# A change to a kernel

A Trainium2 kernel in Tile. Each change is traced through the code before it is run; then its result is given, and at the end why.

## The inputs

From the reference program:

~~~python
D_MODEL = 1024
BATCH = 1
SEQ = 512
DEPTH = 2
MEM_LEN = 256
BRANCH_WIDTH = D_MODEL // 2
N_BRANCH = 4
RWKV_HEAD_DIM = 64
RWKV_HEADS = BRANCH_WIDTH // RWKV_HEAD_DIM
RWKV_LORA = 64
RWKV_GN_EPS = 64e-5
MLA_NOPE = 64
MLA_ROPE = 32
MLA_V = 64
MLA_HEADS = BRANCH_WIDTH // MLA_V
MLA_Q_LORA = 3 * D_MODEL // 8
MLA_KV_LORA = D_MODEL // 4
ROPE_THETA = 10000.0
Q_BLOCK = 128
CONV_KERNEL = 31
XATTN_HEADS = 4
XATTN_HEAD_DIM = BRANCH_WIDTH // XATTN_HEADS
DEEPNORM_ALPHA = (2.0 * DEPTH) ** 0.25
DEEPNORM_BETA = (8.0 * DEPTH) ** -0.25
LN_EPS = 1e-5
RMS_EPS = 1e-6
MASK_VALUE = -1e30
RWKV_SHIFT_COLS = 3 * BRANCH_WIDTH + 2 * RWKV_LORA
SPLIT_SIZES = (
    RWKV_SHIFT_COLS, BRANCH_WIDTH,
    MLA_Q_LORA, MLA_KV_LORA, MLA_ROPE, BRANCH_WIDTH,
    2 * BRANCH_WIDTH, BRANCH_WIDTH,
    BRANCH_WIDTH, BRANCH_WIDTH,
    N_BRANCH * D_MODEL,
)
SPLIT_POINTS = tuple(int(s) for s in np.cumsum(SPLIT_SIZES)[:-1])
IN_COLS = int(sum(SPLIT_SIZES))
~~~

The reference program's inputs, by name, type and shape:

~~~text
x: float32 [1, 512, 1024]
mem: float32 [1, 256, 1024]
positions: int32 [1, 512]
w_in: float32 [2, 1024, 10016]
b_gate: float32 [2, 4, 1024]
rwkv_mu: float32 [2, 1664]
rwkv_w0: float32 [2, 512]
rwkv_w2: float32 [2, 64, 512]
rwkv_a0: float32 [2, 512]
rwkv_a2: float32 [2, 64, 512]
rwkv_k_k: float32 [2, 512]
rwkv_k_a: float32 [2, 512]
rwkv_r_k: float32 [2, 8, 64]
rwkv_lnx_g: float32 [2, 512]
rwkv_lnx_b: float32 [2, 512]
mla_q_norm: float32 [2, 384]
mla_w_uq: float32 [2, 384, 768]
mla_kv_norm: float32 [2, 256]
mla_w_ukv: float32 [2, 256, 1024]
conv_w: float32 [2, 31, 512]
conv_b: float32 [2, 512]
conv_ln_g: float32 [2, 512]
conv_ln_b: float32 [2, 512]
xattn_w_mem_kv: float32 [2, 1024, 1024]
w_o_branch: float32 [2, 4, 512, 1024]
w_out: float32 [2, 1024, 1024]
ln_g: float32 [2, 1024]
ln_b: float32 [2, 1024]
~~~

## The kernel

This version passes the check below. Parts that the changes do not touch are left out, as marked.

~~~python
import math
from contextlib import ExitStack
import numpy as np
import concourse.bass as bass
import concourse.tile as tile
from concourse import mybir
from concourse._compat import with_exitstack
F32 = mybir.dt.float32
F32R = mybir.dt.float32r
BF16 = mybir.dt.bfloat16
I32 = mybir.dt.int32
U8 = mybir.dt.uint8
# ... lines 13 to 15 left out
PSUM = bass.MemoryType.PSUM
# ... lines 17 to 43 left out
_CPARTS = [
    ("ident", 128), ("bones2", 2), ("rn", 8), ("mstr", 64),
    ("minc", 64), ("moff", 64), ("m16", 16), ("bm", 4), ("id2", 128),
# ... lines 47 to 54 left out
class Plan:
# ... lines 56 to 69 left out
        self.slots = {}
# ... lines 71 to 105 left out
    def _step(self, task):
# ... lines 107 to 113 left out
        if cond in ("pe", "small"):
            task[0] += self.lat("", "PE")
    def run(self, stream):
        blocked, over, last = None, False, 0.0
        while True:
# ... lines 119 to 127 left out
            due = min((x for x in self.tasks if not callable(x[2])),
                      key=lambda x: max(x[0], wait) if x[2] == "small" else x[0], default=None)
            at = due and (max(due[0], wait) if due[2] == "small" else due[0])
            if blocked == "pe" or callable(blocked) and blocked() or isinstance(blocked, float) and blocked <= now:
                blocked = None
            if due is not None and at <= now:
                self._step(due)
# ... lines 135 to 140 left out
            else:
                times = [due[0]] if due is not None else []
# ... lines 143 to 153 left out
    def due(self, *aps):
        self.t = max(self.t, *(self.done.get(a.tensor.name, (0.0, ""))[0] for a in aps))
# ... lines 156 to 161 left out
        self.plan, self.eng, self.key = plan, eng, key
# ... lines 163 to 189 left out
class Space:
    def __init__(self, plan, pool, bufs):
        self.plan, self.pool, self.bufs, self.live = plan, pool, bufs, 0
    def take(self, shape, name, n=1, how="pe"):
        while self.live > self.bufs - n:
            yield lambda: self.live <= self.bufs - n
        self.live += n
        ts = [self.tile(shape, F32, "ps", name + "x" * i) for i in range(n)]
        self.plan.due(*ts)
        yield how
        return ts
    def free(self, n=1):
        self.live -= n
    def tile(self, shape, dt, tag, name, bufs=None):
        t = self.pool.tile(shape, dt, tag=tag, name=name, **({} if bufs is None else {"bufs": bufs}))
# ... lines 205 to 207 left out
def trunk_kernel(ctx: ExitStack, tc: tile.TileContext, A, out, dbg=None):
    nc = tc.nc
    plan = Plan(tc.keep_in_program_order)
    V, S, G = Engine(plan, nc.vector, "DVE"), Engine(plan, nc.scalar, "ACT"), Engine(plan, nc.gpsimd, "POOL")
    def MM(o, lhsT, rhs, start, stop, four=False):
        n = 1
        for d in rhs.shape[1:]:
            n *= d
        k, m = lhsT.shape[0], lhsT.shape[-1]
        plan.shape(64 if k <= 64 else 128, 64 if m <= 64 else 128)
        if max(k, m) <= 64:
            c = max(0.42 * n + 1.0, 29.0) if four else max(0.83 * n + 12.0, 59.0)
        elif rhs.dtype != F32 or n < 16:
            c = max(0.4167 * n + 13.0, 109.0) * (2 if rhs.dtype == F32 else 1)
        elif m <= 64:
            c = 0.83 * n + 3.0
        else:
            c = 1.667 * n + 5.0
        plan.op("PE", c, _names(o), _names(lhsT, rhs))
        plan.keep(nc.tensor.matmul(o, lhsT, rhs, start=start, stop=stop))
# ... lines 228 to 238 left out
        return Space(plan, ctx.enter_context(tc.tile_pool(bufs=bufs, **k)), bufs)
    cp = pool(1, name="cp")
    xp = pool(8, name="xp")
    wp = pool(WH, name="wp")
# ... lines 243 to 246 left out
    pa = pool(2, name="pa", space=PSUM)
# ... lines 248 to 255 left out
        pg.bufs = bufs
# ... lines 257 to 259 left out
    def st(name, cols, bufs=8, dt=F32):
# ... lines 261 to 265 left out
    def cc(n):
        return cst[:, CCOL[n][0]:CCOL[n][1]]
    ident, bones2 = cc("ident"), cc("bones2")
    reset = cp.tile([128, 256], BF16, tag="reset", name="reset")
    G.memset(reset, 1.0)
    G.memset(reset[:, 0:256:64], 0.0)
    warm = pp.tile([128, 512], F32, tag="pp", name="warm")
    for i in range(18):
        MM(warm[:, 0:256], reset[:, 0:128], reset, start=True, stop=True)
# ... lines 275 to 279 left out
    G.memset(zero, 0.0)
    mhalf = cp.tile([128, 8], F32, tag="mhalf", name="mhalf")
    G.memset(mhalf, -0.5)
    tsh = cp.tile([128, 512], F32, tag="tsh", name="tsh")
    G.memset(tsh[:, 0:1], 0.0)
    hpads = [cp.tile([128, 542], F32, tag=f"hpad{i}", name=f"hpad{i}") for i in range(2)]
    for t in hpads:
        G.memset(t[:, 0:30], 0.0)
# ... lines 288 to 300 left out
    def params(l):
        prm = cp.tile([128, NP], F32, tag="prm", name=f"prm{l}", bufs=2)
        DMA(prm, A["prm"][l])
        plan.due(prm)
        yield
        h = prm[:, PCOL["w0"]:]
        V.tensor_scalar(out=h, in0=h, scalar1=0.5, scalar2=None, op0=ALU.mult)
        g = PCOL["cln_g"]
        hp = cp.tile([128, 8], F32, tag="hprm", name=f"hprm{l}", bufs=2)
        V.tensor_scalar(out=hp, in0=prm[:, g:g + 8], scalar1=0.5, scalar2=None, op0=ALU.mult)
        om = cp.tile([128, 17], F32, tag="om", name=f"om{l}", bufs=2)
        V.tensor_scalar(out=om[:, 0:13], in0=prm[:, 0:13], scalar1=-1.0, scalar2=1.0, op0=ALU.mult, op1=ALU.add)
        ka = PCOL["k_a"]
        V.tensor_scalar(out=om[:, 13:17], in0=prm[:, ka:ka + 4], scalar1=-1.0, scalar2=1.0, op0=ALU.mult, op1=ALU.add)
# ... lines 315 to 318 left out
    def rotary(pi, invf):
# ... lines 320 to 322 left out
        V.tensor_tensor(
            out=ang.rearrange("p (a b) -> p a b", a=4),
            in0=pf.unsqueeze(2).to_broadcast([128, 4, 16]),
            in1=invf.unsqueeze(1).to_broadcast([128, 4, 16]), op=ALU.mult)
        magic = 1.5 * 2.0 ** 23
        V.tensor_scalar(out=n, in0=ang, scalar1=1.0 / (2.0 * math.pi), scalar2=magic, op0=ALU.mult, op1=ALU.add)
        V.tensor_scalar(out=n, in0=n, scalar1=magic, scalar2=None, op0=ALU.subtract)
        rest = 2.0 * math.pi
        for p in (6.0, 0.28125, 15.0 / 8192.0, 27.0 / 2 ** 18, None):
            piece = rest if p is None else p
            rest -= piece
            V.scalar_tensor_tensor(out=ang, in0=n, scalar=-piece, in1=ang, op0=ALU.mult, op1=ALU.add)
            yield
        V.tensor_scalar(out=ang, in0=ang, scalar1=3.1415925, scalar2=-3.1415925, op0=ALU.min, op1=ALU.max)
        S.activation(sin.rearrange("p a b -> p (a b)"), ang, AF.Sin)
        V.scalar_tensor_tensor(out=n, in0=ang, scalar=-1.0, in1=ang, op0=ALU.mult, op1=ALU.max)
        V.tensor_scalar(out=n, in0=n, scalar1=-1.0, scalar2=math.pi / 2, op0=ALU.mult, op1=ALU.add)
# ... lines 340 to 344 left out
        V.tensor_tensor(out=dst_l, in0=src, in1=dst_h.bitcast(F32), op=ALU.subtract)
    wlive = {"raw": 0, "hl": {}}
    x0 = []
    def weights(name, src, parts, last=False):
        wlive["raw"] += 1
        cols = sum(parts)
        raw = wp.tile([128, 1024], F32, tag="wr", name=name, bufs=WR)[:, 0:cols]
# ... lines 352 to 361 left out
        def run():
            e = 0
            if last:
                for i, (w, c) in enumerate(zip(ws, parts)):
# ... lines 366 to 382 left out
        def half(i, c):
# ... lines 384 to 389 left out
        if name in ("w0", "w1"):
            for i, c in enumerate(parts):
                plan.spawn(half(i, c), plan.done[f"w0{i}" if first else raw.tensor.name][0])
# ... lines 393 to 401 left out
    def mm3(o, lh, ll, rh, rl, first, last):
        MM(o, lh, rl, start=first, stop=False)
        MM(o, lh, rh, start=False, stop=False)
        MM(o, ll, rh, start=False, stop=last)
# ... lines 406 to 412 left out
        ps = pp.tile([128, cols], F32, tag="pp", name="ps_" + name)
# ... lines 414 to 424 left out
    def wide(get, ps, lhs, wait=None):
# ... lines 426 to 451 left out
    def rstd_of(dst, src, scale, eps):
        n = src.shape[-1]
        if isinstance(scale, float):
            G.tensor_scalar(out=dst, in0=src, scalar1=scale, scalar2=eps, op0=ALU.mult, op1=ALU.add)
        else:
            G.tensor_tensor(out=dst, in0=src, in1=scale, op=ALU.mult)
            G.tensor_scalar(out=dst, in0=dst, scalar1=1.0, scalar2=eps, op0=ALU.mult, op1=ALU.add)
        G.tensor_tensor(out=dst, in0=dst, in1=mhalf[:, 0:n], op=ALU.pow)
    HALF = [slice(0, 64), slice(64, 128)]
# ... lines 461 to 469 left out
        return Space(plan, phase[0].enter_context(tc.tile_pool(name=name, bufs=1, reuse_waits="tile")), 1)
    def close_phase():
        phase[0].close()
    def memory_items(l):
        ms = []
        res = {}
        def load(pool):
# ... lines 477 to 483 left out
            for i, (h, lo) in enumerate(hl):
                plan.due(raws[i])
# ... lines 486 to 499 left out
        def values(get):
            if l:
                ps = yield from pg.take([128, 512], f"pmv{l}", 2)
            else:
                ps = [pp.tile([128, 512], F32, tag="pp", name=f"pmv0_{l}")]
                ps += yield from pa.take([128, 512], f"pmv1_{l}")
            yield from wide(get, ps, lambda k, b: [x[:, 128 * b:128 * b + 128] for x in ms[k]])
            def after():
# ... lines 508 to 511 left out
                if l == 0:
                    pa.free()
# ... lines 514 to 519 left out
    def layer_items(l):
        items = []
        L = {}
# ... lines 523 to 532 left out
        def ch_item(i, name, after, ready=None, picked=None):
# ... lines 534 to 542 left out
        def begin(get):
            if l == 0:
# ... lines 545 to 552 left out
                def splits():
                    for k in range(8):
                        plan.due(x0[k])
# ... lines 556 to 569 left out
        def begin_rwkv(get):
# ... lines 571 to 577 left out
            for h in range(2):
                for half in HALF:
                    DMA(raws[h][half], A["w2a2"][l, HALF[h]])
            def parts():
                for h in range(2):
                    plan.due(raws[h])
# ... lines 584 to 586 left out
        def mix(i, ps, dst):
            S.activation(tsh[:, 1:512], ps[:, 0:511], AF.Copy, scale=pr("mu", i))
            V.scalar_tensor_tensor(out=dst, in0=ps, scalar=PRM[l][2][:, i:i + 1], in1=tsh, op0=ALU.mult, op1=ALU.add)
        def wlal(ps):
# ... lines 591 to 593 left out
            for h in range(2):
                m = L["lora"][h][2]
                S.copy(m[HALF[h]], x[HALF[h]])
                V.tensor_tensor(out=m[HALF[1 - h]], in0=x[HALF[h]], in1=m.bitcast(F32)[HALF[h]], op=ALU.subtract)
        state = [None] * 4
        L["yr"] = [None] * 4
        L["units"] = L["chains"] = L["mids"] = L["subs"] = L["read"] = L["fronts"] = L["backs"] = L["ends"] = 0
        quads = [(cp, c2, h) for cp in range(2) for c2 in range(2) for h in range(2)]
        SUB = range(2)
        def chunks(ap):
            return ap.rearrange("p (a b) w -> p b a w", b=2)
        def by2(ap):
            return ap.rearrange("p (a b) w -> p a b w", a=2)
        def both(ap):
            return ap.rearrange("p s (c w) -> p (s c) w", w=64)
        def rwkv_unit(j0, hf, rkv):
            t = f"_{l}_{j0}_{hf}"
            un = j0 + hf
            cs = slice(256 * hf, 256 * hf + 256)
            rr, kr, vr = ([x[n][:, cs] for x in rkv] for n in "rkv")
            js = list(enumerate((j0, j0 + 1)))
            om = PRM[l][2]
            bm = cc("bm")
            def rk(tag, shape, name=None, dt=F32, bufs=1):
                return L["rp"].tile([128] + shape, dt, tag=tag, name=(name or tag) + t, bufs=bufs)
            yield lambda: L["mids"] == un
            th, ta = rk("s0", [2, 256], "th"), rk("s1", [2, 256], "ta")
            for s, j in js:
                z, = yield from pa.take([128, 2, 256], f"zw{s}" + t)
                for i, (h, lo, x) in enumerate(L["lora"]):
                    MM(z[:, i, :], h[:, 128 * j:128 * j + 128], x[:, cs], start=True, stop=False)
                    MM(z[:, i, :], lo[:, 128 * j:128 * j + 128], x[:, cs], start=False, stop=True)
# ... lines 626 to 628 left out
                pa.free()
            S.activation(th, th, AF.Copy, scale=KAPPA, bias=KAPPA)
            yield
            cum, kk, sq = rk("s2", [2, 256], "cum"), rk("s3", [2, 256], "kk"), rk("s5", [2, 256], "sq")
            for s, j in js:
                V.tensor_tensor_scan(out=cum[:, s], data0=reset, data1=th[:, s], initial=0.0, op0=ALU.mult, op1=ALU.add)
# ... lines 635 to 637 left out
            D = rk("M", [8, 65], "D")
            G.memset(D[:, :, 0:1], 1.0)
            S.activation(D[:, :, 1:65], both(cum), AF.Exp, scale=-1.0)
            dl = rk("dl", [8, 1], bufs=2)
            S.copy(dl, D[:, :, 64:65])
            E = rk("s0", [2, 256], "E")
            S.activation(E, cum, AF.Exp)
            bt, kt, w = rk("bt", [2, 256]), rk("kt", [2, 256]), rk("s4", [2, 256], "w")
            V.scalar_tensor_tensor(out=bt, in0=ta, scalar=1.0, in1=kk, op0=ALU.add, op1=ALU.mult)
# ... lines 647 to 650 left out
            AR = rk("AR", [2, 4, 2, 64])
            V.scalar_tensor_tensor(out=AR.rearrange("p s c m w -> p (s c) m w")[:, :, 0, :], in0=both(kk), scalar=-1.0, in1=D[:, :, 0:64], op0=ALU.mult, op1=ALU.mult)
            for s in SUB:
                V.tensor_tensor(out=AR[:, s, :, 1, :], in0=rr[s].rearrange("p (c w) -> p c w", c=4), in1=D[:, 4 * s:4 * s + 4, 1:65], op=ALU.mult)
            yield
            for s in SUB:
# ... lines 657 to 659 left out
            g0, g1 = yield from pg.take([128, 2, 512], "g" + t, 2, "small")
            for s in SUB:
                for cp, c2, h in quads:
                    c = 2 * cp + c2
                    MM(g0[HALF[c2], h, 128 * s + 64 * cp:128 * s + 64 * cp + 64], bt[HALF[h], s, 64 * c:64 * c + 64], AR[HALF[h], s, c, 0], start=True, stop=True, four=True)
            for s in SUB:
                for cp, c2, h in quads:
                    c = 2 * cp + c2
                    MM(g0[HALF[c2], h, 256 + 2 * s + cp:257 + 2 * s + cp], sq[HALF[h], s, 64 * c:64 * c + 64], bones2[HALF[h], h:h + 1], start=True, stop=True, four=True)
            gvs = [g1[:, :, 256 * s:256 * s + 256].rearrange("p h (a w) -> p h a w", a=2) for s in SUB]
            for s in SUB:
                for cp, c2, h in quads:
                    c = 2 * cp + c2
                    MM(gvs[s][HALF[c2], h, cp], kt[HALF[h], s, 64 * c:64 * c + 64], AR[HALF[h], s, c].rearrange("p m w -> p (m w)"), start=True, stop=True, four=True)
            yield
            s1, rn = st("s1" + t, 8), rk("rn", [2, 4], bufs=2)
# ... lines 676 to 679 left out
            M = rk("M", [8, 65]).rearrange("p c w -> p (c w)")[:, 0:512].rearrange("p (s c w) -> p s c w", s=2, c=4)
            gm = g0[:, :, 0:256].rearrange("p h (s c w) -> p s h c w", s=2, c=2)
            for cp in range(2):
                V.tensor_tensor(out=M.rearrange("p s (a b) w -> p s a b w", b=2)[:, :, :, cp], in0=gm[:, :, ::-1, 1] if cp else gm[:, :, :, 0],
                                in1=rn[:, :, cp:4:2].unsqueeze(3).to_broadcast([128, 2, 2, 64]), op=ALU.mult)
            pg.free()
            M8 = M.rearrange("p s c w -> p (s c) w")
            Mc = rk("zc", [8, 16], "Mc")
            V.tensor_scalar(out=Mc, in0=M8[:, :, 0:16], scalar1=bm[:, 0:1], scalar2=None, op0=ALU.mult)
            for b in range(1, 4):
                V.scalar_tensor_tensor(out=Mc, in0=M8[:, :, 16 * b:16 * b + 16], scalar=bm[:, b:b + 1], in1=Mc, op0=ALU.mult, op1=ALU.add)
            V.tensor_tensor(out=Mc, in0=Mc, in1=cc("m16").unsqueeze(1).to_broadcast([128, 8, 16]), op=ALU.mult)
            d1, d2 = scr[un % 2]
            W, ZT, tmp = L["blk"]
            zt = []
            def substitution():
                plan.due(Mc)
                yield
                DMA(d1.rearrange("(c p t) -> p c t", c=8, t=16), Mc)
                plan.due(d1)
# ... lines 700 to 702 left out
                plan.due(W)
                yield
                zz = ZT[:, 0]
                G.tensor_scalar(out=zz, in0=W, scalar1=1.0, scalar2=0.0, op0=ALU.mult, op1=ALU.add)
                G.memset(zz.rearrange("p a b -> p (a b)")[:, 0:256:17], 1.0)
                for q in range(1, 15):
                    n = 15 - q
                    o = tmp[:, 0:q * n].rearrange("p (a b) -> p a b", a=q)
                    G.tensor_tensor(out=o, in0=zz[:, 0:q, q:q + 1].to_broadcast([64, q, n]),
                                    in1=W[:, q:q + 1, q + 1:16].to_broadcast([64, q, n]), op=ALU.mult)
                    G.tensor_tensor(out=zz[:, 0:q, q + 1:16], in0=zz[:, 0:q, q + 1:16], in1=o, op=ALU.add)
                    if q % 2:
                        yield
                G.tensor_scalar(out=ZT[:, 1], in0=zz.rearrange("p a b -> p b a"), scalar1=1.0, scalar2=0.0, op0=ALU.mult, op1=ALU.add)
                plan.due(ZT)
                yield
                DMA(d2.rearrange("(z q e) -> q z e", z=2, q=64), ZT.rearrange("p z a b -> p z (a b)"))
                plan.due(d2)
# ... lines 721 to 725 left out
                for s in SUB:
                    for h in range(2):
                        DMA(zc[HALF[h], 4 * s:4 * s + 4], d4[s, h])
# ... lines 729 to 732 left out
            NQ = [rk(f"s{2 + s}", [4, 2, 64], f"NQ{s}") for s in SUB]
            mask = cst[:, CCOL["mstr"][0]:CCOL["minc"][1]]
            for s in SUB:
                yield "slack"
                V.tensor_tensor(out=NQ[s].rearrange("p (h a) m w -> p h a (m w)", h=2), in0=gvs[s],
                                in1=mask.unsqueeze(1).unsqueeze(1).to_broadcast([128, 2, 2, 128]), op=ALU.mult)
            pg.free()
            rbh, rbl = rk("s0", [2, 256], "rbh", F32R), rk("s1", [2, 256], "rbl", F32R)
# ... lines 741 to 745 left out
            V.tensor_tensor(out=M8, in0=M8, in1=cc("moff").unsqueeze(1).to_broadcast([128, 8, 64]), op=ALU.mult)
# ... lines 747 to 749 left out
            bo, = yield from pa.take([128, 512], "bo" + t)
            MM(bo, bones, rbl.rearrange("p s w -> p (s w)"), start=True, stop=False)
            MM(bo, bones, rbh.rearrange("p s w -> p (s w)"), start=False, stop=True)
# ... lines 753 to 758 left out
            pa.free()
            BP = [rk(f"s{s}", [4, 128], f"BP{s}") for s in SUB]
            def tokens(n, src, dst):
                ps, = yield from pa.take([128, 512], f"tk{n}" + t)
                for s in SUB:
                    for cp in range(2):
                        TR(ps[:, 256 * s + 128 * cp:256 * s + 128 * cp + 128], src[s][:, 128 * cp:128 * cp + 128])
                yield
                dst = dst()
                for s in SUB:
                    S.copy(by2(dst[s]), ps[:, 256 * s:256 * s + 256].rearrange("p (a h w) -> p h a w", a=2, h=2))
                pa.free()
                return dst
            def place(tag, name):
                x = rk(tag, [2, 4, 64], name)
                return [x[:, s] for s in SUB]
            yield from tokens(0, [bt[:, s] for s in SUB], lambda: [x[:, :, 0:64] for x in BP])
            bk1 = yield from tokens(1, [kt[:, s] for s in SUB], lambda: place("kt", "bk1"))
            yield lambda: L["subs"] > un and L["ends"] >= un - 1
            zc, tc_, zq = zt
            plan.due(zc, tc_, zq)
            yield
            T, Q, Zd = (rk(n, [2, 4, 64]) for n in "TQZ")
            V.tensor_tensor(out=T.rearrange("p s c (b t) -> p (s c) b t", b=4), in0=tc_.unsqueeze(2).to_broadcast([128, 8, 4, 16]),
                            in1=bm.unsqueeze(1).unsqueeze(3).to_broadcast([128, 8, 4, 16]), op=ALU.mult)
            for x, src in ((Zd, zc), (Q, zq)):
                for b in range(4):
                    S.activation(x.rearrange("p s c (b t) -> p (s c) b t", b=4)[:, :, b], src, AF.Copy, scale=bm[:, b:b + 1])
            yield
            L["fronts"] += 1
            x0, y0 = yield from pg.take([128, 2, 512], "x0" + t, 2, "small")
            x0, y0 = (x.rearrange("p c (q s a w) -> p q s c a w", q=2, s=2, a=2) for x in (x0, y0))
            for q, a, b in ((0, M, T), (1, T, M)):
                for s in SUB:
                    for cp, c2, h in quads:
                        MM(x0[HALF[h], q, s, c2, cp], a[HALF[c2], s, 2 * h + cp], b[HALF[c2], s, 2 * h + cp], start=True, stop=True, four=True)
            one = [ident[half, half] for half in HALF]
            for s in SUB:
                for cp, c2, h in quads:
                    c = 2 * cp + c2
                    MM(y0[HALF[c2], 0, s, h, cp], bt[HALF[h], s, 64 * c:64 * c + 64], AR[HALF[h], s, c, 1], start=True, stop=True, four=True)
                for cp, c2, h in quads:
                    MM(y0[HALF[h ^ cp], 1, s, h, c2], AR[HALF[h], s, 2 * cp + c2, 0], one[h], start=True, stop=True, four=True)
            yield
            P, PT = rk("T", [2, 4, 64], "P"), rk("PT", [2, 4, 64])
            for x, q in ((P, 0), (PT, 1)):
                for c2, copy in ((0, S.copy), (1, V.tensor_copy)):
                    copy(x.rearrange("p s (a b) w -> p b s a w", b=2)[:, c2], x0[:, q, :, c2])
            pg.free()
            def others():
                yield
                for s in SUB:
                    V.tensor_tensor(out=by2(BP[s])[:, :, :, 64:128], in0=y0[:, 0, s],
                                    in1=cc("minc").unsqueeze(1).unsqueeze(1).to_broadcast([128, 2, 2, 64]), op=ALU.mult)
                for s in SUB:
                    S.copy(by2(RA[s])[:, :, :, 64:128], y0[:, 1, s].rearrange("p h c w -> p c h w"))
                pg.free()
                vt.extend((yield from tokens(2, vr, lambda: place("bt", "vt"))))
            vt = []
            RA = [rk(f"s{4 + s}", [4, 128], f"RA{s}") for s in SUB]
            L["read"] += hf
            plan.spawn(others())
            yield
            x1, = yield from pg.take([128, 2, 512], "x1" + t, 1, "small")
            x1 = x1.rearrange("p h (q s w) -> p q s h w", q=2, s=2)
            for q, a, b in ((0, P, Zd), (1, PT, P)):
                for s in SUB:
                    for cp, c2, h in quads:
                        MM(x1[HALF[c2], q, s, h, 64 * cp:64 * cp + 64], a[HALF[h], s, 2 * cp + c2], b[HALF[h], s, 2 * cp + c2], start=True, stop=True, four=True)
            yield
            PP, QQ = rk("T", [2, 4, 64], "PP"), rk("PT", [2, 4, 64], "QQ")
            hw = "p s (h a) w -> p s h (a w)"
            V.tensor_tensor(out=QQ.rearrange(hw, h=2), in0=x1[:, 0], in1=Q.rearrange(hw, h=2), op=ALU.add)
            V.tensor_tensor(out=PP.rearrange(hw, h=2), in0=x1[:, 1], in1=cc("id2").unsqueeze(1).unsqueeze(1).to_broadcast([128, 2, 2, 128]), op=ALU.add)
            pg.free()
            yield
            yield lambda: vt
            x2, = yield from pg.take([128, 2, 512], "x2" + t, 1, "small")
            x2 = x2.rearrange("p c (q s a w) -> p q s c a w", q=2, s=2, a=2)
            for s in SUB:
                for cp, c2, h in quads:
                    MM(x2[HALF[h], 0, s, c2, cp], PP[HALF[c2], s, 2 * h + cp], QQ[HALF[c2], s, 2 * h + cp], start=True, stop=True, four=True)
            for s in SUB:
                for cp, c2, h in quads:
# ... lines 843 to 848 stand in the diff
                for s in SUB:
                    copy(by2(RA[s])[:, c2, :, 0:64], x2[:, 1, s, c2])
            pg.free()
            yield
            va, = yield from pg.take([128, 2, 512], "va" + t, 1, "small")
            va = va.rearrange("p h (s a w) -> p s h a w", s=2, a=2)
            for s in SUB:
                for cp, c2, h in quads:
                    MM(va[HALF[c2], s, h ^ cp, cp], Z[HALF[h ^ cp], s, 2 * cp + c2], RA[s][HALF[h ^ cp], 2 * c2 + h], start=True, stop=True, four=True)
            yield
            VA = [rk(f"s{4 + s}", [4, 128], f"VA{s}") for s in SUB]
            for s in SUB:
                V.tensor_tensor(out=by2(VA[s]), in0=va[:, s], in1=rn[:, s].rearrange("p (h a) -> p h a", h=2).unsqueeze(3).to_broadcast([128, 2, 2, 128]), op=ALU.mult)
            pg.free()
            yield
            yield lambda: L["chains"] == un
            gbs = yield from pg.take([128, 2, 512], "gb" + t, 2, "small")
            gb, hh, y0 = ([x[:, :, a:b].rearrange("p c (a w) -> p c a w", a=2) for x in gbs] for a, b in ((0, 256), (256, 384), (384, 512)))
            for s in SUB:
                for cp, c2, h in quads:
                    MM(gb[s][HALF[h], c2, cp], VA[s][HALF[c2], 2 * (h ^ cp) + cp, 64:128], BP[s][HALF[c2], 2 * h + cp], start=True, stop=True, four=True)
                for cp in range(2):
                    for first in (True, False):
                        for c2 in range(2):
                            for h in range(2):
                                e = 2 * h + cp
                                x, y = (bk1[s][:, e], vt[s][:, e]) if first else (BP[s][:, e, 0:64], VA[s][:, 2 * (h ^ cp) + cp, 0:64])
                                MM(hh[s][HALF[h], c2, cp], x[HALF[c2]], y[HALF[c2]], start=first, stop=not first, four=True)
                for h in range(2):
                    for first in (True, False):
                        for cp in range(2):
                            for c2 in range(2):
                                e = 2 * h + cp
# ... lines 882 to 891 stand in the diff
            pg.free(2)
            L["mids"] += 1
            yield lambda: L["chains"] == un and (un == 3 or L["fronts"] > un + 1)
            states = [[zero, zero] if hf == 0 else [state[j] for s, j in js]]
            for c in range(4):
                e = 2 * (c % 2) + c // 2
# ... lines 898 to 906 stand in the diff
                    for s in SUB:
                        V.scalar_tensor_tensor(out=s1[:, s], in0=ps[:, s], scalar=dl[:, 4 * s + c], in1=H[:, s, e], op0=ALU.mult, op1=ALU.add)
                    pa.free()
                    states.append([s1[:, s] for s in SUB])
                    yield
            for s, j in js:
                state[j] = states[-1][s]
            yield lambda: un == 3 or L["backs"] > un + 1
            ps, = yield from pg.take([128, 2, 512], "yb" + t, 1, "small")
            yp = ps[:, :, 0:256].rearrange("p h (s a w) -> p s h a w", s=2, a=2)
            for s in SUB:
                for cp, c2, h in quads:
                    MM(yp[HALF[c2 ^ cp], s, h, c2], B[HALF[h], s, 2 * c2 + cp], states[2 * cp + c2][s][HALF[h]], start=True, stop=True, four=True)
            yield
            yb = rk("T", [2, 4, 64], "yb")
            for s in SUB:
                V.tensor_tensor(out=chunks(yb[:, s]), in0=yp[:, s], in1=chunks(Y0[:, s]), op=ALU.add)
            pg.free()
            L["chains"] += 1
            yield
            bs, mv = rk("gs", [48]), rk("gm", [16])
            y8 = yb.rearrange("p s e w -> p (s e) w")
            for e in range(8):
                if e % 2 == 0 and un < 3:
                    yield "slack"
                V.bn_stats(bs[:, 6 * e:6 * e + 6], y8[:, e])
            if un < 3:
                yield "slack"
            for e in range(8):
                V.bn_aggr(mv[:, 2 * e:2 * e + 2], bs[:, 6 * e:6 * e + 6])
            rs = st("gr" + t, 8)
            rstd_of(rs, mv.rearrange("p (e s) -> p e s", s=2)[:, :, 1], 1.0, GN_EPS)
            yield
            mr = st("mr" + t, 8)
            V.scalar_tensor_tensor(out=mr, in0=mv.rearrange("p (e s) -> p e s", s=2)[:, :, 0], scalar=-1.0, in1=rs, op0=ALU.mult, op1=ALU.mult)
            yield
            for e in range(8):
                S.activation(y8[:, e], y8[:, e], AF.Identity, scale=rs[:, e:e + 1], bias=mr[:, e:e + 1])
            ps, = yield from pa.take([128, 512], "ty" + t)
            plan.due(yb)
            yield "pe"
            for a in range(4):
                TR(ps[:, 128 * a:128 * a + 128], y8[:, 2 * a:2 * a + 2].rearrange("p e w -> p (e w)"))
            L["ends"] += 1
            yield
            for s, j in js:
                if un < 3:
                    yield "slack"
                for a in range(2):
                    src = ps[:, 256 * s + 128 * a:256 * s + 128 * a + 128].rearrange("p (c w) -> p c w", c=2)
                    o = rr[s].rearrange("p (b a w) -> p b a w", b=2, a=2)[:, :, a]
                    if a:
                        src = src[:, ::-1]
                    V.scalar_tensor_tensor(out=o, in0=src, scalar=pr("lnx_g", j), in1=o, op0=ALU.mult, op1=ALU.add)
            pa.free()
            yield
            L["units"] += 1
            if L["units"] == 4:
                close_phase()
                banks(4)
                L["rwkv"] = True
        def room():
            return min(adds[0:8]) > 0
        rkv = [{} for _ in range(4)]
        def rkv_items(j):
            def take(n, i):
                def after(ps):
                    d = u(f"{n}{j}" + t_)
                    mix(4 * i + j, ps, d)
                    rkv[j][n] = d
                    if n == "v" and j % 2:
                        for hf in range(2):
                            plan.spawn(rwkv_unit(j - 1, hf, rkv[j - 1:j + 1]))
                return after
            for i, n in enumerate("rkv"):
                ch_item(4 * i + j, f"{n}{j}", take(n, i), lambda: "lora" in L and (j < 2 or L["read"] or room()))
        cacc = [None] * 4
        L["vals"] = L["glus"] = 0
        L["nacc"], L["taps"] = 0, [0] * 4
        yconv = []
        def taps(i, hpad):
            a = u(f"cacc{i}" + t_)
            V.tensor_scalar(out=a, in0=hpad[:, 0:512], scalar1=hp("conv_w", 31 * i), scalar2=pr("conv_b", i), op0=ALU.mult, op1=ALU.add)
            yield
            for k in range(1, 31):
                V.scalar_tensor_tensor(out=a, in0=hpad[:, k:k + 512], scalar=hp("conv_w", 31 * i + k), in1=a, op0=ALU.mult, op1=ALU.add)
                L["taps"][i] = k
                yield "slack"
            cacc[i] = a
            L["nacc"] += 1
            if L["nacc"] == 4:
                yield from conv_norm()
        def conv_norm():
            ntok = []
            yield lambda: added[3] == 8
            for tb in range(4):
                ps, = yield from pa.take([128, 512], f"ct{tb}" + t_)
# ... lines 1004 to 1008 left out
                pa.free()
# ... lines 1010 to 1014 left out
                plan.due(rs)
# ... lines 1016 to 1020 left out
            for i in range(4):
                ps, = yield from pa.take([128, 512], f"cb{i}" + t_)
                plan.due(*ntok)
# ... lines 1024 to 1029 left out
                pa.free()
                S.activation(t, z, AF.Tanh, scale=0.5)
                V.scalar_tensor_tensor(out=z, in0=t, scalar=1.0, in1=z, op0=ALU.add, op1=ALU.mult)
                yconv.append(z)
                yield
        def conv_items(i):
# ... lines 1036 to 1040 left out
            def val(ps):
                hpad = hpads[i % 2]
                V.scalar_tensor_tensor(out=hpad[:, 30:542], in0=d["t"], scalar=1.0, in1=ps, op0=ALU.add, op1=ALU.mult)
# ... lines 1044 to 1056 left out
        def xhead(h, q):
# ... lines 1058 to 1060 left out
            for tp in range(2):
                ps, = yield from pa.take([128, 2, 256], f"xs{h}{tp}" + t_)
                P = u(f"xP{h}{tp}" + t_)
# ... lines 1064 to 1069 left out
                pa.free()
                Ps.append(P)
                yield
            PT = []
            for mb in range(2):
                ps, = yield from pa.take([128, 512], f"xt{h}{mb}" + t_)
                plan.due(*Ps)
# ... lines 1077 to 1082 left out
                pa.free()
                PT.append(p)
            yield
            ps, = yield from pa.take([128, 512], f"xo{h}" + t_)
            for mb in range(2):
                mm3(ps, *(x[:, 128 * h:128 * h + 128] for x in vm[mb]), *PT[mb], mb == 0, mb == 1)
# ... lines 1089 to 1091 left out
            pa.free()
# ... lines 1093 to 1101 left out
        def m(name, cols, tag, bufs, p=128, dt=F32):
            return L["mp"].tile([p, cols], dt, tag=tag, name=name, bufs=bufs)
        def rope(x1, x2, ts, bc):
# ... lines 1105 to 1107 left out
            V.tensor_tensor(out=x2, in0=ts[2], in1=ts[3], op=ALU.add)
        def lat_item(nb):
            def run(get):
                if nb == l:
                    ps = yield from pg.take([128, 336], f"pl{nb}" + t_, 4)
                else:
                    if nb == 0:
                        yield lambda: turned[0] == 8
                    ps = yield from pa.take([128, 336], f"pl{nb}" + t_, 2)
                    ps = [pp.tile([128, 336], F32, tag="pp", name=f"pl{nb}{i}" + t_) for i in range(2)] + ps
                for k in range(8):
                    h, lo = yield from get()
                    yield from part(X[l], k)
                    if l == nb == k == 0:
                        for a, b in ((0, h), (1, h), (0, lo)):
                            for tb in range(4):
                                MM(ps[tb], X[l][k][a][:, 128 * tb:128 * tb + 128], b, start=a == 0 and b is h, stop=False)
# ... lines 1125 to 1140 left out
                for tb in range(4):
# ... lines 1142 to 1149 left out
                    elif tb > 1:
                        pa.free()
# ... lines 1152 to 1156 left out
        def key_rotary():
            kpe, ts = L["kpe"], u("rk" + t_, 256)
# ... lines 1159 to 1161 left out
            ps, = yield from pa.take([128, 512], "kr" + t_)
            plan.due(kpe)
# ... lines 1164 to 1169 left out
            pa.free()
            plan.due(*kr)
# ... lines 1172 to 1177 left out
        def latents():
# ... lines 1179 to 1185 left out
            rstd_of(rsl, ssl, cc("rn"), RMS_EPS)
            plan.due(rsl)
# ... lines 1188 to 1192 left out
            for i in range(5):
                src, k = (latq, i) if i < 3 else (latk, i - 3)
                g = pr("q_norm", k) if i < 3 else pr("kv_norm", k)
                ps, = yield from pa.take([128, 512], f"lt{i}" + t_)
                plan.due(*src)
# ... lines 1198 to 1204 left out
                pa.free()
# ... lines 1206 to 1209 left out
        def token_blocks(get, ks, name, cols, after):
            w = []
            for tb in range(4):
# ... lines 1213 to 1216 left out
                for i, k in enumerate(ks):
# ... lines 1218 to 1240 left out
        def query_rotary(qp):
            for tp in range(2):
# ... lines 1243 to 1246 left out
                rope(q4[:, :, :, 0:16], q4[:, :, :, 16:32], ts,
                     lambda f: f[:, 2 * tp:2 * tp + 2, :].unsqueeze(2).to_broadcast([128, 2, 8, 16]))
                yield
            for g in range(2):
                ps, = yield from pa.take([128, 512], f"qr{g}" + t_)
                plan.due(*qp)
# ... lines 1253 to 1258 left out
                pa.free()
                qpe.append(t)
        def pair_item(hh):
            def run(get):
# ... lines 1263 to 1273 left out
                for w, ks, T, n, s in ((wq, range(3), qT, "q", MSCALE), (wk, range(3, 5), kT, "k", 1.0)):
                    ps = pp.tile([128, 512], F32, tag="pp", name=f"p{n}{hh}" + t_)
                    for i, k in enumerate(ks):
# ... lines 1277 to 1280 left out
                    plan.spawn(heads(T, ps, n, s, there))
# ... lines 1282 to 1284 left out
        def heads(T, ps, n, s, there):
# ... lines 1286 to 1289 left out
            plan.due(*parts)
            yield
            for i, x in enumerate(parts):
                for h in range(2):
                    y = T[h][i]
                    DMA(y[0:64].bitcast(F32), x[HALF[h]].bitcast(F32), f"{n}{i}{h}" + y.tensor.name)
                    there.append(f"{n}{i}{h}" + y.tensor.name)
        def pair(hh, qT, kT, there):
            yield lambda: L["turn"] == hh and len(there) == 8
            mo, = yield from pg.take([128, 512], f"mo{hh}" + t_)
# ... lines 1300 to 1310 left out
        def mla_block(hh, h, i, T, mo, two, done):
# ... lines 1312 to 1314 left out
            ps, = yield from pg.take([128, n], "ms" + q)
            mm3(ps, *(x[:, dg] for x in T[0]), *(x[:, 0:n] for x in T[1]), True, False)
            MM(ps[:, dg], idb, causal, start=False, stop=True)
            yield
            P = m("mP" + q, 512, "mP", 3)[:, 0:n]
# ... lines 1320 to 1328 left out
            ps, = yield from pg.take([128, n], "mt" + q)
# ... lines 1330 to 1343 left out
            yield "small"
            for b in range(4):
                for kb in range(b + 1):
                    for half in range(2):
                        e = (0, 128, 0, 384)[b] + 128 * kb
                        MM(mo[HALF[half], 128 * b:128 * b + 128], vtok[kb][:, 128 * hh + 64 * half:128 * hh + 64 * half + 64],
                           two[half, b // 2][:, e:e + 128], start=kb == 0, stop=kb == b)
# ... lines 1351 to 1363 left out
        def gate_items(n, base, name, ready, ys, res, op):
            for i in range(4):
                def after(ps, i=i):
# ... lines 1367 to 1369 left out
                    V.scalar_tensor_tensor(out=g, in0=t, scalar=1.0, in1=ps, op0=ALU.add, op1=ALU.mult)
                    def fin():
# ... lines 1372 to 1377 left out
                        plan.due(y)
# ... lines 1379 to 1389 left out
        def merge_items(n, ys):
            for d2 in range(4):
# ... lines 1392 to 1397 left out
                def run(get, d2=d2):
                    wo, ts = [], []
                    for b in range(2):
# ... lines 1401 to 1417 left out
                        if merged[d] is None:
                            mg = u(f"merged{d}" + t_)
                            merged[d] = mg
                            V.scalar_tensor_tensor(out=mg, in0=t, scalar=1.0, in1=ps, op0=ALU.add, op1=ALU.mult)
                        else:
                            mt = sp.tile([128, 512], F32, tag="mt", bufs=1, name=f"mt{n}{d}" + t_)
                            V.scalar_tensor_tensor(out=mt, in0=t, scalar=1.0, in1=ps, op0=ALU.add, op1=ALU.mult)
                            V.tensor_tensor(out=merged[d], in0=merged[d], in1=mt, op=ALU.add)
# ... lines 1426 to 1435 left out
        def half(i, y, g):
            V.scalar_tensor_tensor(out=y, in0=y, scalar=0.5, in1=g, op0=ALU.mult, op1=ALU.mult)
        def bias(i, y, g):
            V.scalar_tensor_tensor(out=y, in0=y, scalar=pr("lnx_b", i), in1=g, op0=ALU.add, op1=ALU.mult)
        Y = [[None] * 4 for _ in range(4)]
        E = {}
        def end_items():
# ... lines 1443 to 1449 left out
            def opening():
# ... lines 1451 to 1460 left out
                def affine(ll):
                    res = []
                    for n in ("ln_g", "ln_b"):
                        for i in range(2):
                            b = ep.tile([128, 512], F32, tag=f"{n}{i}{ll}", name=f"{n}{i}_{ll}" + t_)
                            DMA(b, A[n][ll, 512 * i:512 * i + 512].unsqueeze(0).to_broadcast([128, 512]))
# ... lines 1467 to 1471 left out
                if l:
                    ab = yield from affine(l - 1)
                    def residual():
                        for i in range(zn):
                            for tb in range(4):
# ... lines 1477 to 1480 left out
                                V.tensor_tensor(out=z, in0=z, in1=b, op=ALU.add)
# ... lines 1482 to 1521 left out
            def out_after(tb, ps, col):
                w = min(ps.shape[1], zw)
                for c in range(col, col + ps.shape[1], w):
# ... lines 1525 to 1528 left out
                    V.tensor_tensor(out=zs, in0=zs, in1=ps[:, c - col:c - col + w], op=ALU.add)
# ... lines 1530 to 1539 left out
            def out_item(half):
# ... lines 1541 to 1544 left out
                def run(get):
                    ps = yield from pg.take([128, 512], f"pz{half}" + t_, 4)
                    yield from wide(get, ps, lambda k, tb: [x[:, 128 * tb:128 * tb + 128] for x in merged[k]], there)
                    def after():
                        for tb in range(4):
                            yield from out_after(tb, ps[tb], 512 * half)
# ... lines 1551 to 1553 left out
                item([(A["w_out"][l, half, i], (512, 512)) for i in range(4)], run)
# ... lines 1555 to 1569 left out
            def norm(tb):
# ... lines 1571 to 1578 left out
                if last:
# ... lines 1580 to 1582 left out
                    plan.due(rs)
# ... lines 1584 to 1586 left out
                if last:
                    ways = [(i, slice(0, zw), "V" if i < near else "G" if i == 3 else "AV") for i in (3, 0, 1, 2)]
                    if tb == 3:
                        ways = [(3, slice(128, 256), "G"), *ways[1:], (3, slice(0, 128), "V2")]
                    for i, c, way in sorted(ways, key=lambda x: x[0] * (-1 if tb < 2 else 1)):
                        if way in ("G", "AV"):
                            S.activation(z[tb][i][:, c], z[tb][i][:, c], AF.Identity, scale=rs, bias=nb)
                    for i, c, way in ways:
# ... lines 1595 to 1597 left out
                        if way[0] == "V":
                            V.scalar_tensor_tensor(out=y, in0=y, scalar=rs, in1=b, op0=ALU.mult, op1=ALU.add)
                        else:
                            eng = G if way == "G" else V
                            eng.tensor_tensor(out=y, in0=y, in1=g, op=ALU.mult)
                            eng.tensor_tensor(out=y, in0=y, in1=b, op=ALU.add)
                        if tb < 3 or way != "G":
# ... lines 1605 to 1618 left out
            def features(k, zs):
                ps, = yield from pa.take([128, 512], f"xT{k}" + t_)
                plan.due(*zs)
# ... lines 1622 to 1629 left out
                pa.free()
# ... lines 1631 to 1671 left out
        gate_items(2, CH_CG, "cg", lambda i: len(yconv) > i, yconv, Y[2], half)
# ... lines 1673 to 1678 left out
    def stream(items):
        items, todo, held, runs = list(items), [], [], []
        count, look = [0], [3]
        def pick():
            for n, (blocks, run, ready, _, _) in enumerate(items):
# ... lines 1684 to 1689 left out
            for n, (blocks, run, ready, _, soon) in enumerate(items):
# ... lines 1691 to 1729 left out
    plan.run(stream([it for l in range(LAYERS) for it in layer_items(l)]))
# ... lines 1731 to 1734 left out
def _chan(a):
    return a.reshape(-1, 128).T
def _constants():
    c = {}
    r = np.arange(64)
    c["ident"] = np.eye(128, dtype=np.float32)
    bones = np.kron(np.eye(2, dtype=np.float32), np.ones((64, 64), np.float32))
    c["bones2"] = np.kron(np.eye(2, dtype=np.float32), np.ones((64, 1), np.float32))
# ... lines 1743 to 1749 left out
    c["id2"] = np.tile(np.eye(64, dtype=np.float32), (2, 2))
# ... lines 1751 to 1755 left out
def layout(x, mem, positions, w_in, b_gate, rwkv_mu, rwkv_w0, rwkv_w2, rwkv_a0, rwkv_a2, rwkv_k_k, rwkv_k_a,
           rwkv_r_k, rwkv_lnx_g, rwkv_lnx_b, mla_q_norm, mla_w_uq, mla_kv_norm, mla_w_ukv, conv_w, conv_b,
           conv_ln_g, conv_ln_b, xattn_w_mem_kv, w_o_branch, w_out, ln_g, ln_b):
    L = LAYERS
    a = {}
    a["xT"] = _pk(x[0].T)
    a["xtok"] = x[0].reshape(4, 128, DM).transpose(1, 0, 2)
    a["memT"] = _pk(mem[0].T).reshape(128, 2048)
    a["pos"] = positions[0].reshape(4, 128).T
# ... lines 1765 to 1789 left out
    for l in range(L):
        p = {
# ... lines 1792 to 1796 left out
            "conv_w": conv_w[l].T.reshape(4, 128, 31).transpose(1, 0, 2).reshape(128, 124),
# ... lines 1798 to 1803 left out
def kernel(**inputs):
# ... lines 1805 to 1808 left out
    aps = {n: nc.dram_tensor(f"in_{n}_dram", a.shape, mybir.dt.from_np(a.dtype), kind="ExternalInput").ap()
# ... lines 1810 to 1815 left out
~~~

## The check

Each version is built for the chip and then run in the instruction-level simulator with its race detector on. The run must end, and the outputs must be finite and agree with the reference within bounds. A version can fail by a data race, a semaphore race, a deadlock, NaN or inf, wrong values, a read of memory that it has not written, or a refusal by the build. The simulator fills memory that was never written with NaN and refuses most reads of bytes that still belong to an earlier tile. Tile gives a tile its slot at its first write; tiles of one tag take their slots in the order in which the code first writes them, while other ready work may be reordered; a deadlock over slots is found when the kernel is built.

## Change 1, to the kernel above

~~~diff
--- before.py
+++ after.py
@@ -843,6 +843,11 @@
                     MM(x2[HALF[h ^ cp], 1, s, c2, h], NQ[s][HALF[c2], 2 * h + cp, 0], vt[s][HALF[c2], 2 * h + cp], start=True, stop=True, four=True)
             L["backs"] += 1
             yield
+            diag = [rk(n, [4, 128], f"Gd{s}") for s, n in enumerate(("T", "PT"))] if un == 3 else None
+            if diag:
+                for x in diag:
+                    for i in range(2):
+                        G.memset(x[HALF[i], :, 64 - 64 * i:128 - 64 * i], 0.0)
             Z = rk("Z", [2, 4, 64], "Zi")
             for c2, copy in ((0, S.copy), (1, V.tensor_copy)):
                 copy(Z.rearrange("p s (a b) w -> p b s a w", b=2)[:, c2], x2[:, 0, :, c2])
@@ -882,10 +887,15 @@
                                 x, y = (NQ[s][:, e, 1], vt[s][:, e]) if first else (BP[s][:, e, 64:128], VA[s][:, 2 * (h ^ cp) + cp, 0:64])
                                 MM(y0[s][HALF[c2 ^ cp], c2, h], x[HALF[c2]], y[HALF[c2]], start=first, stop=not first, four=True)
             yield
-            Gs, H, B, Y0 = (rk(tag, [2, 4, 64], n) for tag, n in ((n, n) for n in ("Gs", "H", "B", "Y0")))
+            Gs = None if diag else rk("Gs", [2, 4, 64])
+            H, B, Y0 = (rk(n, [2, 4, 64]) for n in ("H", "B", "Y0"))
             for s in SUB:
                 V.tensor_tensor(out=by2(H[:, s]), in0=hh[s], in1=chunks(dl[:, 4 * s:4 * s + 4]).to_broadcast([128, 2, 2, 64]), op=ALU.mult)
-                V.tensor_tensor(out=by2(Gs[:, s]), in0=gb[s][:, :, :, 0:64], in1=cc("id2")[:, 0:64].unsqueeze(1).unsqueeze(1).to_broadcast([128, 2, 2, 64]), op=ALU.add)
+                eye = cc("id2")[:, 0:64].unsqueeze(1).unsqueeze(1).to_broadcast([128, 2, 2, 64])
+                for i in range(2) if diag else ():
+                    V.tensor_tensor(out=by2(diag[s][HALF[i], :, 64 * i:64 * i + 64]), in0=gb[s][HALF[i], :, :, 0:64], in1=eye[HALF[i]], op=ALU.add)
+                if not diag:
+                    V.tensor_tensor(out=by2(Gs[:, s]), in0=gb[s][:, :, :, 0:64], in1=eye, op=ALU.add)
                 S.copy(by2(Y0[:, s]), y0[s])
             for s in SUB:
                 V.tensor_tensor(out=by2(B[:, s]), in0=gb[s][:, :, :, 64:128], in1=chunks(AR[:, s, :, 1, :]), op=ALU.add)
@@ -898,9 +908,14 @@
                 if hf == 0 and c == 0:
                     states.append([H[:, s, 0] for s in SUB])
                 elif hf == 0 or c < 3:
-                    ps, = yield from pa.take([128, 2, 64], f"w{c}" + t, 1, "small")
+                    ps, = yield from pa.take([128, 2, 64], f"w{c}" + t, 1, "pe" if diag else "small")
+                    if diag:
+                        plan.due(*(x for s in SUB for x in (diag[s], states[c][s])))
+                        yield "pe"
                     for s in SUB:
-                        for half in HALF:
+                        if diag:
+                            MM(ps[:, s], diag[s][:, e], states[c][s], start=True, stop=True)
+                        for half in () if diag else HALF:
                             MM(ps[half, s], Gs[half, s, e], states[c][s][half], start=True, stop=True)
                     yield
                     s1 = rk("S", [2, 64], f"S{c}", bufs=4)
~~~

### Trace

1. The diff, hunk by hunk.
 - Hunk 1, after `L["backs"] += 1` and `yield`: when `un == 3`, two tiles `Gd0`, `Gd1` of [128, 4, 128] F32 in tags "T" and "PT" (`rk` default `bufs=1`), each with two POOL memsets on off-diagonal quarters.
 - Hunk 2: `Gs` is made only when `diag` is None; H, B, Y0 keep their tags. For unit 3, DVE writes the diagonal quarters of `Gd` from `gb` in PSUM plus `id2`.
 - Hunk 3: the `pa.take` of `w{c}` uses "pe" for unit 3, a `plan.due` and a `yield "pe"` are added, and one K=128, M=128 matmul per s replaces two half matmuls. The PSUM tile [128, 2, 64] is unchanged.

2. Shape and arithmetic. [4, 128] is 512 floats, 2048 bytes per partition, equal to the [2, 4, 64] tiles of "T" and "PT", so the slots do not grow. The memset for i=0 covers partitions 0-63, columns 64:128; for i=1 partitions 64-127, columns 0:64. The DVE write for i covers `HALF[i]`, columns `64 * i:64 * i + 64`. All four quarters are written under the right name before the matmul. `diag[s][:, e]` is then blockdiag(G0, G1), and its transpose times `states[c][s]` gives the two former half products. Values close.

3. Legality. The memset is POOL into SBUF. In `V.tensor_tensor(out=by2(diag[s][HALF[i], :, 64 * i:64 * i + 64]), in0=gb[s][HALF[i], ...], in1=eye[HALF[i]]` there is one PSUM input and one SBUF input, with matching start partitions. The Trainium skill's PSUM page says at most one tensor input of a VectorE instruction may come from PSUM; that holds. The matmul output is 64 fp32 columns per s, within one bank. Each s runs with `start=True, stop=True`; the second one clears bits only, not the first one's data, and nothing accumulates. This closes.

4. Slot lifetimes inside unit 3. Tag "T" sequence in the unit: T, P, PP, Gd0, yb. PP's last reads are the x2 matmuls `MM(x2[HALF[h], 0, s, c2, cp], PP[...], QQ[...]`, issued before the memsets, so Gd0 can take PP's slot and Gd1 can take QQ's. The last read of Gd0 is the matmul at c=2 (`hf == 0 or c < 3`, hf=1), issued before unit 3's `yb = rk("T", ...)`. Within one unit the order closes.

5. Is another unit using tag "T" in that window? `rk` allocates from `L["rp"]` with the same tags for all units, and `un = j0 + hf` gives 0, 1, 2, 3 for (0,0), (0,1), (2,0), (2,1). Units overlap:
 - Unit 3 starts at `yield lambda: L["mids"] == un`, mids = 3, which unit 2 sets before its state chain.
 - Unit 2 then stops at `yield lambda: L["chains"] == un and (un == 3 or L["fronts"] > un + 1)`, needing fronts > 3. Unit 3 makes fronts 4 after its own T is written.
 - Unit 2, after its four chain steps, stops at `yield lambda: un == 3 or L["backs"] > un + 1`, needing backs > 3. Only unit 3's `L["backs"] += 1` makes it 4.
 - Only then does unit 2 take the "yb" bank, issue 16 matmuls, yield, and do `yb = rk("T", [2, 4, 64], "yb")`.
 So the passing order of tag "T" is T3, P3, PP3, yb2, yb3. The wait on backs exists between PP3's last reader and yb2.

6. Where does Gd0 of unit 3 fall in that order? After backs becomes 4, unit 3 has one plain `yield`, then the memsets. Unit 2 must, after the same event, pass its wait, pass the take with "small", issue its 16 matmuls behind the x2 matmuls on PE, yield again for them, and only then write yb2. The x2 matmuls are already issued and end before those of yb. The natural order is PP3, Gd0, yb2, yb3. The body of `Plan.run` is partly left out, so the exact times are not proved from print; the other order is taken up in step 8.

7. Follow order Gd0, yb2. With one slot, yb2's first write, the DVE `V.tensor_tensor(out=chunks(yb[:, s]), in0=yp[:, s], ...)`, waits until Gd0 is released. Gd0 is released after all its accessors, among them the DVE diagonal writes and the matmuls at c = 0, 1, 2 of unit 3. Those are emitted after unit 3 passes `yield lambda: L["chains"] == un`, chains == 3. Unit 2 does `L["chains"] += 1` after it emits the yb2 adds. So on DVE the yb2 adds stand ahead of Gd0's diagonal writes, given `Plan(tc.keep_in_program_order)`. The adds wait for the matmuls, the matmuls wait for the diagonal writes, and these stand behind the adds in DVE order. That is a cycle. Independently of DVE order, the tile is still live in code order when yb2 asks for the only slot of tag "T".

8. Order yb2, Gd0, were the planner to choose it. Gd0's POOL memset then waits for yb2's release, whose last reader is `TR(ps[:, 128 * a:128 * a + 128], y8...)`. Before it comes `rstd_of(rs, ...)`, which runs on `G`. If the memset is emitted before that `rstd_of`, POOL order holds the memset ahead of the work it needs, again a cycle. Only a memset emitted after unit 2's `rstd_of`, past its bn_stats with "slack" yields, would be free. One plain yield after x2 does not reach that far.

9. Does some wait keep unit 3 behind unit 2's end? `yield lambda: L["subs"] > un and L["ends"] >= un - 1` asks for ends >= 2, met by units 0 and 1. Making it wait for unit 2 would itself be circular, since unit 2 needs fronts and backs of unit 3. No such wait is printed before the memsets.

10. Tag "PT". Its users are PT, QQ and Gd1; unit 2's late part takes no "PT" tile, and unit 3 is the last unit of the layer. Gd1 therefore closes. The next layer opens its rwkv space after `close_phase()`, at units == 4.

11. Remaining places. Omitting Gs for unit 3 leaves no reader: `for half in () if diag else HALF` skips it. For unit 3 `states[0]` is `[state[j] for s, j in js]`, and hf is 1, so the `zero` pair is not used. The added `plan.due` on `diag[s]` and the states only moves planned time. These close.

12. Weighing. Arithmetic, legality and sizes hold. The fault is the one slot of tag "T": Gd0 is held from before unit 2's yb until after unit 3's chain, while unit 3's chain needs unit 2 past yb. The reverse order escapes only if the memset comes late. The forecast is a slot deadlock found when the kernel is built.

Verdict before the run: it deadlocks (chance of passing: 4 in 100).

### Result

The version deadlocked.

~~~text
DeadlockException: Deadlock detected!
Tile w94_6968 (needed by I-6969, InstDMACopy from kernel.py::237) is waiting for a slot of tag 'wr' of pool 'wp' (bufs=2); all of that tag's slots are held by w92_6753, w93_6903.
Tile yb_0_2_0_6745 (needed by I-6746, InstTensorTensor from kernel.py::188) is waiting for a slot of tag 'T' of pool 'rp0' (bufs=1); all of that tag's slots are held by Gd0_0_2_1_6684.
If the tiles on a line above must be live at the same time, raise bufs= for their tag or give some of them another tag.
  line 1827, in kernel: with tile.TileContext(nc) as tc:
~~~

## Trying a fix

Steps 5 to 7 found it: yb_0_2_0_6745 waits for rp0's one T slot, held by Gd0_0_2_1_6684; the wr line is likely a consequence. Gd0 needs a slot no later unit-2 tile wants: Gs, first written after chains == 3. Unit 3's yb likewise needs ends >= 3.

~~~diff
--- before.py
+++ after.py
@@ -844,9 +844,4 @@
             L["backs"] += 1
             yield
-            diag = [rk(n, [4, 128], f"Gd{s}") for s, n in enumerate(("T", "PT"))] if un == 3 else None
-            if diag:
-                for x in diag:
-                    for i in range(2):
-                        G.memset(x[HALF[i], :, 64 - 64 * i:128 - 64 * i], 0.0)
             Z = rk("Z", [2, 4, 64], "Zi")
             for c2, copy in ((0, S.copy), (1, V.tensor_copy)):
@@ -868,4 +863,9 @@
             yield
             yield lambda: L["chains"] == un
+            diag = [rk(n, [4, 128], f"Gd{s}") for s, n in enumerate(("Gs", "PT"))] if un == 3 else None
+            if diag:
+                for x in diag:
+                    for i in range(2):
+                        G.memset(x[HALF[i], :, 64 - 64 * i:128 - 64 * i], 0.0)
             gbs = yield from pg.take([128, 2, 512], "gb" + t, 2, "small")
             gb, hh, y0 = ([x[:, :, a:b].rearrange("p c (a w) -> p c a w", a=2) for x in gbs] for a, b in ((0, 256), (256, 384), (384, 512)))
@@ -927,5 +927,5 @@
             for s, j in js:
                 state[j] = states[-1][s]
-            yield lambda: un == 3 or L["backs"] > un + 1
+            yield lambda: L["ends"] >= 3 if un == 3 else L["backs"] > un + 1
             ps, = yield from pg.take([128, 2, 512], "yb" + t, 1, "small")
             yp = ps[:, :, 0:256].rearrange("p h (s a w) -> p s h a w", s=2, a=2)
~~~

At chains == 3 every read of unit 2's Gs has been emitted, and unit 3 makes no other Gs tile, so Gd0 waits only for earlier work. The 2048-byte slot does not grow. The ends wait keeps unit 3's yb behind unit 2's transposes, which need nothing later from unit 3. The remaining risk is a shifted schedule meeting a slot or bank order in left-out lines; it looks modest. Chance of passing: 84 in 100.

The patched version passed the check.

The run confirms that with Gd0 in "Gs" and later memsets the kernel builds and passes in the simulator; it was not run on a chip. "wr" was untouched, which agrees with "likely a consequence". "Unit 3's yb likewise needs ends >= 3" is too strong: the kernel before the change passed without that wait, and no run tested it alone. The patch cures the fault; the memsets are now emitted only after unit 2's chain.

## Why change 1 failed

The deciding rule comes from the code order and the message: a one-slot tag is held until its tile's last user, so a holder can never give the slot up when a remaining user of it must run after the waiter, by data or by the kept program order. Here Gd0's diagonal writes stand behind unit 2's yb adds in DVE order.

Before the change `Gs` had its own tag, written only after `yield lambda: L["chains"] == un`, and nothing took "T" between PP and unit 2's yb.

On a chip. The build stops while the instructions are being ordered, so no program exists and nothing reaches a chip.

The trace in hindsight. Steps 5 and 7 decided it, and they hold: step 7 has "Unit 2 does `L["chains"] += 1` after it emits the yb2 adds", and the message names that holder and that waiter.

Step 6 rested on left-out lines of `Plan.run` for the order of Gd0 and yb2. The result settles it: Gd0 got the slot before yb, so the opposite order in step 8 was not run. Step 10's clearing of "PT" agrees with the message, which has no "PT" line, and with the patched version, which keeps Gd1 in "PT". The "wr" line was not forecast; the patched version passed with that tag unchanged.

To carry over. When a tile moves into a one-slot tag shared by interleaved generators, list every unit's first write to that tag in code order, and check that the new tile's last user is emitted before the first write of the tag's next tile, or at least does not have to run after it, following the counters each unit waits on.
